# A change to a kernel

A Trainium2 kernel in raw Bass. Each change is traced through the code before it is run; then its result is given, and at the end why.

## The inputs

From the reference program:

~~~python
D_MODEL = 1024
BATCH = 1
SEQ = 1024
DEPTH = 1
HEAD_DIM = 64
N_SB_HEADS = 8
N_FOX_HEADS = 8
D_SB = N_SB_HEADS * HEAD_DIM
D_FOX = N_FOX_HEADS * HEAD_DIM
D_MIX = D_SB + D_FOX
D_IN = 3 * D_SB + 3 * D_FOX + D_MIX + N_FOX_HEADS
Q_BLOCK = 128
EPS = 1e-6
kernel_name = "hybrid_stickbreaking_fox_adaln"
_drawn_inputs = setup_inputs
def setup_inputs(seed: int = 0) -> dict:
    key = jax.random.key(seed)
    ks = jax.random.split(key, 12)
    x = jax.random.normal(ks[0], (BATCH, SEQ, D_MODEL), jnp.float32)
    c = jax.random.normal(ks[1], (BATCH, D_MODEL), jnp.float32)
    w_ada = jax.random.normal(ks[2], (DEPTH, D_MODEL, 3 * D_MODEL), jnp.float32) * (0.1 * D_MODEL ** -0.5)
    b_ada = jax.random.normal(ks[3], (DEPTH, 3 * D_MODEL), jnp.float32) * 0.02
    g_norm = 1.0 + 0.02 * jax.random.normal(ks[4], (DEPTH, D_MODEL), jnp.float32)
    w_in = jax.random.normal(ks[5], (DEPTH, D_MODEL, D_IN), jnp.float32) * (D_MODEL ** -0.5)
    b_f = (jnp.linspace(1.0, 6.0, N_FOX_HEADS, dtype=jnp.float32)[None, :]
           + 0.1 * jax.random.normal(ks[6], (DEPTH, N_FOX_HEADS), jnp.float32))
    g_grp = 1.0 + 0.02 * jax.random.normal(ks[7], (DEPTH, D_MIX), jnp.float32)
    w_out = jax.random.normal(ks[8], (DEPTH, D_MIX, D_MODEL), jnp.float32) * (D_MIX ** -0.5)
    g_final = 1.0 + 0.02 * jax.random.normal(ks[9], (D_MODEL,), jnp.float32)
    return {"x": x, "c": c, "w_ada": w_ada, "b_ada": b_ada, "g_norm": g_norm,
            "w_in": w_in, "b_f": b_f, "g_grp": g_grp, "w_out": w_out, "g_final": g_final}
def setup_inputs(seed=0):
    import zlib
    import numpy as np
    out = dict(_drawn_inputs(seed))
    spreads = {}
    factors = {'g_norm': 3.303, 'g_grp': 5.587, 'g_final': 2.848}
    for name, (base, spread) in spreads.items():
        noise = np.random.default_rng([zlib.crc32(name.encode()), seed]).standard_normal(out[name].shape)
        drawn = base * np.exp(spread * noise) if base else spread * noise
        out[name] = __import__('jax').numpy.asarray(drawn.astype(out[name].dtype))
    for name, factor in factors.items():
        out[name] = (out[name] * factor).astype(out[name].dtype)
    return out
~~~

## The kernel

This version passes the check below. Parts that the changes do not touch are left out, as marked.

~~~python
from contextlib import ExitStack
import numpy as np
import concourse.bass as bass
from concourse import mybir
def hybrid_trunk_kernel(nc, x, c, w_ada_t, b_ada_cols, g_norm_cols, w_in, b_f_col, g_grp_cols, w_out, g_final,
                        identity, out):
    fp32 = mybir.dt.float32
    fp32r = mybir.dt.float32r
    bf16 = mybir.dt.bfloat16
    ALU = mybir.AluOpType
    ACT = mybir.ActivationFunctionType
    P = 128
    SEQ, D = x.shape
    HD = 64
    DC = D // P
    TB = SEQ // P
    HALF = 512
    NHALF = SEQ // HALF
    N_TYPE = 512
    PAIRS = 2 * N_TYPE // P
    STEPS = 2 * TB
    UNITS = PAIRS * STEPS
# ... lines 23 to 37 left out
    def numbered(events):
        return {e: i + 1 for i, e in enumerate(events)}
    blocks = [(0, "q"), (0, "k"), (0, "v"), (-1, "f")]
# ... lines 41 to 46 left out
    units = [(0, "q", 0), (0, "k", 0), (0, "q", 1), (0, "k", 1)]
    units += [(p, kind, h) for p, kind in blocks[2:] for h in range(NHALF)]
    block_no = {b: i for i, b in enumerate(blocks)}
    unit_no = {u: i for i, u in enumerate(units)}
    def w_columns(p, kind):
# ... lines 52 to 54 left out
        base = 6 * N_TYPE + t * N_TYPE if kind == "g" else (3 * t + "qkv".index(kind)) * N_TYPE
        return w_in[:, base + P * j:base + P * (j + 1)], P
    all_units = list(range(UNITS))
    S_PIECE = numbered([(g, j) for g in all_units for j in range(len(pieces(g)))])
    SB_PIECE = numbered([(g, j) for g in all_units if is_sb(g) for j in range(len(pieces(g)))])
    FX_PIECE = numbered([(g, j) for g in all_units if not is_sb(g) for j in range(len(pieces(g)))])
# ... lines 61 to 85 stand in the diff
    wo_tiles = w_out.rearrange("(m p) n -> m p n", p=P)
    ctx = ExitStack()
    with ctx:
        def sb(name, shape, dt=fp32):
            return ctx.enter_context(nc.sbuf_tensor(name, shape, dt))
# ... lines 91 to 96 stand in the diff
        h_hi = sb("h_hi", [P, DC, SEQ], fp32r)
        h_lo = sb("h_lo", [P, DC, SEQ], fp32r)
        w_raw = sb("w_raw", [P, DC, P])
        w_hi = sb("w_hi", [P, 2, DC, P], fp32r)
        w_lo = sb("w_lo", [P, 2, DC, P], fp32r)
        stacks = sb("stacks", [P, 2, 2, 3, SEQ], fp32r)
        v_stack = sb("v_stack", [P, 2, 2, TB, P], fp32r)
        pt_hi = sb("pt_hi", [P, TB, 2 * P], fp32r)
        pt_lo = sb("pt_lo", [P, TB, 2 * P], fp32r)
        work = sb("work", [P, 9, SEQ])
        U = [work[:, 0, :], work[:, 1, :]]
        R = [work[:, 2, :], work[:, 3, :]]
        CUM = [work[:, 4, :], work[:, 5, :]]
# ... lines 110 to 115 stand in the diff
        mask_f = sb("mask_f", [P, 2, P])
        mask_bf = sb("mask_bf", [P, 2, P], bf16)
        ones = sb("ones", [P, 1])
        small = sb("small", [P, 192])
# ... lines 120 to 122 left out
        g_grp_sb = small[:, 56:64]
# ... lines 124 to 127 left out
        rms_y = small[:, 112:128]
# ... lines 129 to 134 left out
        row_inv = small[:, 172:174]
        bf_neg = small[0:8, 174:175]
        psum = ctx.enter_context(nc.psum_tensor("psum", [P, 8, 512], fp32))
        PROJ = [psum[:, 0, :], psum[:, 1, :]]
        SCORE = [psum[:, 2, :], psum[:, 3, :], psum[:, 4, :]]
        TRANS = [psum[:, 5, :], psum[:, 6, :]]
# ... lines 141 to 152 left out
        s_rn = sem("s_rn")
# ... lines 154 to 161 left out
        s_wraw = sem("s_wraw")
        s_whi = sem("s_whi")
        s_wlo = sem("s_wlo")
        s_proj = sem("s_proj")
        s_phi = sem("s_phi")
        s_plo = sem("s_plo")
# ... lines 168 to 171 left out
        s_score = sem("s_score")
# ... lines 173 to 178 left out
        s_prob = sem("s_prob")
        s_t = sem("s_t")
        s_thi = sem("s_thi")
        s_tfree = sem("s_tfree")
        s_pv = sem("s_pv")
        s_pvs = sem("s_pvs")
        s_pvd = sem("s_pvd")
# ... lines 186 to 210 stand in the diff
            return XBANK[n] if n < 8 else XBANK[2 + (n - 8) % 6]
        def w_slot(b):
            return b % 2
        def y_parts(m):
# ... lines 215 to 228 stand in the diff
            sp.dma_start(CUM[0], c[0:1, :].partition_broadcast(P)).then_inc(s_c, 16)
            for t in range(4):
                sp.dma_start(work[:, t, :], x_tiles[t]).then_inc(s_x[t], 16)
            def load_w(b):
                p, kind = blocks[b]
                src, n = w_columns(p, kind)
# ... lines 235 to 243 stand in the diff
                if n >= 4:
                    sp.wait_ge(s_ada, n - 3)
                sp.dma_start(work[:, WA_SLOT[n % 4], :], ada_tiles[n]).then_inc(s_wa[n % 4], 16)
# ... lines 247 to 249 left out
            for t in range(4):
                sp.dma_start(work[:, t, :], x_tiles[4 + t]).then_inc(s_x[t], 16)
            load_w(2)
            def load_gate(n):
                sp.dma_start(work[:, n % 4, :], ada_tiles[2 * DC + n]).then_inc(s_wg[n % 4], 16)
# ... lines 255 to 262 left out
            sp.wait_ge(s_gate, 1)
            sp.dma_start(gate_dram.rearrange("a (b p) -> p (a b)", p=P), a_cols,
# ... lines 265 to 295 stand in the diff
                if i == 3 and p % 2 == 0:
                    sp.wait_ge(s_cum, 16)
                    if p >= 2:
# ... lines 299 to 321 stand in the diff
            pool.wait_ge(s_mask, 1)
            nc.gpsimd.affine_select(out=mask_f[:, 0, :], in_=mask_f[:, 0, :], compare_op=ALU.is_gt, fill=MASKED,
# ... lines 324 to 326 left out
            def split_w(b):
                if b >= 2:
                    pool.wait_ge(s_proj, unit_no[blocks[b - 2] + (1,)] + 1)
                pool.wait_ge(s_wraw, 16 * (b + 1))
                nc.gpsimd.tensor_scalar(w_hi[:, w_slot(b)], w_raw[:], 1.0, 1.0, ALU.mult, ALU.mult).then_inc(s_whi, 1)
# ... lines 332 to 343 stand in the diff
                pool.wait_ge(s_hf, n + 1)
                th, d = n // DC, n % DC
                cols = slice(th * HALF, (th + 1) * HALF)
                nc.gpsimd.tensor_tensor(h_lo[:, d, cols], CUM[1][:, (n % 2) * HALF:(n % 2 + 1) * HALF],
                                        h_hi[:, d, cols].bitcast(fp32), ALU.subtract).then_inc(s_hlo, 1)
# ... lines 349 to 370 left out
            for g in range(UNITS):
# ... lines 372 to 374 left out
                if g + 1 < UNITS and not is_sb(g + 1):
                    fx_probs(g + 1)
                if g + 2 < UNITS and is_sb(g + 2):
                    sb_probs(g + 2)
# ... lines 379 to 393 stand in the diff
            act.dma_start(b_ada_sb, b_ada_cols).then_inc(s_const, 16)
            act.dma_start(g_norm_sb, g_norm_cols).then_inc(s_const, 16)
            act.dma_start(g_grp_sb, g_grp_cols).then_inc(s_const, 16)
            act.dma_start(b_f_sb, b_f_col).then_inc(s_const, 16)
            act.wait_ge(s_c, 16)
            nc.scalar.activation(CUM[1], CUM[0], ACT.Sigmoid).then_inc(s_csig, 1)
# ... lines 400 to 416 left out
            def proj_out(u):
# ... lines 418 to 422 left out
                if kind == "q":
                    nc.scalar.activation(stacks[0:HD, st, 0, 0, cols], bank[0:HD, :], ACT.Copy, scale=SCALE)
                    nc.scalar.activation(stacks[0:HD, st, 1, 0, cols], bank[HD:P, :], ACT.Copy,
                                         scale=SCALE).then_inc(s_phi, 1)
                elif kind == "k":
                    for a in range(2):
                        src = bank[a * HD:(a + 1) * HD, :]
                        nc.scalar.activation(stacks[0:HD, st, a, 1, cols], src, ACT.Copy)
                        last = nc.scalar.activation(stacks[HD:P, st, a, 1, cols], src, ACT.Copy)
                    last.then_inc(s_phi, 1)
                elif kind == "v":
                    if p >= 2:
                        act.wait_ge(s_tfree, T_ITEM["SS", p - 2, 0])
# ... lines 436 to 450 stand in the diff
                        bank = SCORE[(S_PIECE[g, j] - 1) % 3][:, 0:e - a]
                        nc.scalar.activation(U[g % 2][:, a:e], bank, ACT.Sigmoid)
                        nc.scalar.activation(R[g % 2][:, a:e], bank, ACT.Sigmoid, scale=-1.0).then_inc(s_sig, 1)
# ... lines 454 to 465 left out
            def vt_out(p):
                for j in range(2):
# ... lines 468 to 473 left out
                    last.then_inc(s_thi, 1)
            def pt_out(g):
                for j, (a, e) in enumerate(tgroups(g)):
                    n = T_ITEM["T", g, j]
                    act.wait_ge(s_t, n)
                    if j == 0 and g % 2 == 0 and g >= 2:
                        act.wait_ge(s_pv, g // 2)
                    bank = TRANS[(n - 1) % 2][:, 0:(e - a) * P].rearrange("p (b q) -> p b q", q=P)
                    nc.scalar.activation(pt_hi[:, a:e, (g % 2) * P:(g % 2 + 1) * P], bank,
# ... lines 483 to 507 stand in the diff
            for n in range(DC):
# ... lines 509 to 518 left out
            act.wait_ge(s_phi, 2 * N_FIRST)
            nc.scalar.activation(CUM[1][0:8, :], CUM[1][0:8, :], ACT.Exp, scale=-1.0).then_inc(s_fa, 1)
            act.wait_ge(s_fa, 1)
            nc.scalar.activation(CUM[1][0:8, :], CUM[1][0:8, :], ACT.Ln, bias=1.0).then_inc(s_fa, 1)
            act.wait_ge(s_ada, 3 * DC)
            scores_out(0)
            scores_out(1)
# ... lines 526 to 540 stand in the diff
                    vt_out(p)
                pt_out(g)
                if g + 2 < UNITS:
# ... lines 544 to 549 stand in the diff
            act.wait_ge(s_pv, GROUPS)
# ... lines 551 to 556 left out
        def _(dve):
# ... lines 558 to 619 left out
            def proj_out(u):
# ... lines 621 to 627 left out
                if kind == "q":
# ... lines 629 to 632 left out
                    last.then_inc(s_plo, 1)
                elif kind == "k":
                    for a in range(2):
                        for half in range(2):
                            last = nc.vector.tensor_tensor(
                                stacks[half * HD:(half + 1) * HD, st, a, 2, cols], bank[a * HD:(a + 1) * HD, :],
# ... lines 639 to 646 stand in the diff
                        dve.wait_ge(s_f, 1)
                    nc.vector.tensor_scalar(G_T[0:8, cols], bank[0:8, :], -1.0, bf_neg, ALU.mult,
                                            ALU.add).then_inc(s_plo, 1)
            def p_col(p):
                return (p % 2) * (PAIRS // 2) + p // 2
# ... lines 652 to 663 left out
                dve.wait_ge(s_t, T_ITEM["T", g - 2, len(tgroups(g - 2)) - 1])
# ... lines 665 to 705 left out
            def pt_out(g):
                for j, (a, e) in enumerate(tgroups(g)):
                    n = T_ITEM["T", g, j]
                    dve.wait_ge(s_thi, T_HI["T", g, j])
                    bank = TRANS[(n - 1) % 2][:, 0:(e - a) * P].rearrange("p (b q) -> p b q", q=P)
                    q0 = (g % 2) * P
                    nc.vector.tensor_tensor(pt_lo[:, a:e, q0:q0 + P], bank, pt_hi[:, a:e, q0:q0 + P].bitcast(fp32),
                                            ALU.subtract).then_inc(s_tfree, 1)
            def split_y(m, source):
                hi, lo = y_parts(m)
                n = Y_SPLIT[m]
# ... lines 717 to 734 stand in the diff
            proj_out(0)
# ... lines 736 to 758 left out
            nc.vector.tensor_tensor_scan(CUM[0][0:8, :], G_T[0:8, :], CUM[1][0:8, :], 0.0, ALU.add,
                                         ALU.add).then_inc(s_f, 2)
            scores_out(0)
            scores_out(1)
            for g in range(UNITS):
                p, i = g // STEPS, g % STEPS
                if g + 1 < UNITS and not is_sb(g + 1):
                    inverse_sum(g + 1)
                u = 2 * N_FIRST + 8 * p + i // 2
                if g % 2 == 0 and g >= 2:
# ... lines 769 to 784 stand in the diff
                    proj_out(u)
# ... lines 786 to 820 stand in the diff
            def final_norm(t):
# ... lines 822 to 839 stand in the diff
            pe.wait_ge(s_xn, 4)
            def transpose_x(n):
# ... lines 842 to 845 left out
                for t in range(4):
                    last = nc.tensor.transpose(psum[:, x_piece_bank(n), t * P:(t + 1) * P],
                                               work[:, t, d * P:(d + 1) * P], ident[:])
                last.then_inc(s_xt, 1)
# ... lines 850 to 899 left out
            def transpose_v(p):
                pe.wait_ge(s_phi, unit_no[p, "v", 1] + 1)
                for j in range(2):
# ... lines 903 to 906 left out
                    last.then_inc(s_t, 1)
            def transpose_probs(g):
                pe.wait_ge(s_prob, g + 1)
                for j, (a, e) in enumerate(tgroups(g)):
                    bank = next_bank(("T", g, j))
                    for k in range(a, e):
                        last = nc.tensor.transpose(bank[:, (k - a) * P:(k - a + 1) * P],
                                                   U[g % 2][:, k * P:(k + 1) * P], ident[:])
                    last.then_inc(s_t, 1)
# ... lines 916 to 923 stand in the diff
                g = 2 * q + 1
                pe.wait_ge(s_tfree, T_ITEM["T", g, len(tgroups(g)) - 1])
                if q >= 1:
                    pe.wait_ge(s_pvd, q)
                for k in range(qb + 2):
                    c0 = 0 if k <= qb else P
                    for n, src in enumerate((pt_hi, pt_lo)):
# ... lines 931 to 962 stand in the diff
                transpose_x(n)
# ... lines 964 to 974 left out
            for g in range(UNITS):
                p, i = g // STEPS, g % STEPS
# ... lines 977 to 1003 stand in the diff
    def columns(v):
        return np.ascontiguousarray(np.asarray(v).reshape(-1, 128).T)
# ... lines 1006 to 1027 left out
~~~

## The check

Each version is built for the chip and then run in the instruction-level simulator with its race detector on. The run must end, and the outputs must be finite and agree with the reference within bounds. A version can fail by a data race, a semaphore race, a deadlock, NaN or inf, wrong values, a read of memory that it has not written, or a refusal by the build. The simulator fills memory that was never written with NaN and refuses most reads of bytes that still belong to an earlier tile.

## Change 1, to the kernel above

~~~diff
--- before.py
+++ after.py
@@ -61,25 +61,33 @@
     SB_UNIT = numbered([g for g in all_units if is_sb(g)])
     FX_UNIT = numbered([g for g in all_units if not is_sb(g)])
     piece_list = list(S_PIECE)
+    def squares_step(p):
+        return 3 if p == PAIRS - 1 else 4
     t_items = []
     for g in all_units + [UNITS]:
         p, i = g // STEPS, g % STEPS
         if g < UNITS and i == 0:
             t_items += [("V", p, 0), ("V", p, 1)]
-        if p >= 1 and i == (4 if g < UNITS else 0) or g == UNITS:
+        if g == UNITS or p >= 1 and i == squares_step(p):
             t_items.append(("SS", p - 1, 0))
         if g < UNITS:
             t_items += [("T", g, j) for j in range(len(tgroups(g)))]
     T_ITEM = numbered(t_items)
     T_HI = numbered([e for e in t_items if e[0] != "SS"])
     LO_UNITS = numbered([u for u in units if u[1] != "v"])
-    Y_ORDER = [6, 0, 2, 4, 1, 3, 5, 7]
-    Y_SPLIT = numbered(Y_ORDER)
-    Y_AT = {1: 6, 2: 0, 3: 2, 4: 4, 5: 1, 6: 3, 8: 5}
-    Y_LOADS = [0, 2, 4, 1, 3, 5]
     LAST = PAIRS - 1
-    WO_FROM = 4
-    OP_FROM = STEPS - TB
+    Y_SPLIT = numbered([LAST - 1, LAST])
+    jobs = [("w", h, m) for h in range(NHALF) for m in range(DC)]
+    jobs += [("y", h, m) for m in range(LAST - 1) for h in range(NHALF)]
+    job_steps = [(p, i) for p in (1, 3) for i in (1, 2, 4, 5, 7, 8, 10, 11)]
+    job_steps += [(LAST - 2, i) for i in (1, 2, 3, 5, 6, 7, 9, 10, 11, 12)] + [(LAST, 0), (LAST, 1)]
+    JOB_AT = dict(zip(job_steps, range(len(jobs))))
+    JOBS_BY = {p: sum(q <= p for q, _ in job_steps) for p in range(-1, PAIRS)}
+    sb_units = [(t + a, h) for t in range(0, TB, 2) for h in range(2) for a in range(2)]
+    SB_FROM = 4
+    SB_AT = {i: range((i - SB_FROM) * len(sb_units) // (STEPS - SB_FROM),
+                      (i - SB_FROM + 1) * len(sb_units) // (STEPS - SB_FROM)) for i in range(SB_FROM, STEPS)}
+    SB_NO = numbered(sb_units)
     x_tiles = x.rearrange("(t p) d -> t p d", p=P)
     out_tiles = out.rearrange("(t p) d -> t p d", p=P)
     ada_tiles = w_ada_t.rearrange("(n p) k -> n p k", p=P)
@@ -91,6 +99,8 @@
         def sem(name):
             return ctx.enter_context(nc.semaphore(name))
         y_dram = nc.dram_tensor("y_scratch", (PAIRS, P, SEQ), fp32, kind="Internal").ap()
+        y_split_dram = nc.dram_tensor("y_split_scratch", (PAIRS, P, 2, SEQ), fp32, kind="Internal").ap()
+        w_split_dram = nc.dram_tensor("w_split_scratch", (NHALF, 2, P, DC, HALF), fp32, kind="Internal").ap()
         c_dram = nc.dram_tensor("forget_scratch", (8, SEQ), fp32, kind="Internal").ap()
         sb_dram = nc.dram_tensor("sb_out_scratch", (TB, P, D), fp32, kind="Internal").ap()
         gate_dram = nc.dram_tensor("gate_scratch", (1, D), fp32, kind="Internal").ap()
@@ -110,6 +120,7 @@
         VT = work[:, 6, :]
         O_T = work[:, 7, :]
         G_T = work[:, 8, :]
+        gate_half = sb("gate_half", [P, HALF])
         o_shift = sb("o_shift", [P, 2, 2 * P])
         ident = sb("ident", [P, P])
         ident_bf = sb("ident_bf", [P, P], bf16)
@@ -186,25 +197,32 @@
         s_y = sem("s_y")
         s_sq = sem("s_sq")
         s_yst = sem("s_yst")
-        s_yld = [sem(f"s_yld{i}") for i in range(4)]
         s_yhi = sem("s_yhi")
         s_ylo = sem("s_ylo")
-        s_zst = sem("s_zst")
-        s_zld = [sem(f"s_zld{i}") for i in range(2)]
+        s_grow = sem("s_grow")
+        s_jld = [sem(f"s_jld{i}") for i in range(2)]
+        s_jsc = sem("s_jsc")
+        s_jhi = sem("s_jhi")
+        s_jlo = sem("s_jlo")
+        s_jst = [sem(f"s_jst{i}") for i in range(2)]
+        s_ypl = [sem(f"s_ypl{i}") for i in range(PAIRS - 2)]
+        s_wol = [sem(f"s_wol{i}") for i in range(4)]
+        s_zx = sem("s_zx")
+        s_zst = [sem(f"s_zst{i}") for i in range(TB - 2)]
+        s_zld = [sem(f"s_zld{i}") for i in range(TB - 2)]
         s_wg = [sem(f"s_wg{i}") for i in range(4)]
         s_id = sem("s_id")
         s_gate = sem("s_gate")
         s_gst = sem("s_gst")
         s_row = sem("s_row")
         s_op = sem("s_op")
+        s_opb = sem("s_opb")
         s_osb = sem("s_osb")
-        s_ofx = sem("s_ofx")
-        s_gated = sem("s_gated")
         s_fin = sem("s_fin")
         s_fsq = sem("s_fsq")
         s_done = sem("s_done")
         s_xr = [sem(f"s_xr{i}") for i in range(2)]
-        s_store = [sem(f"s_store{i}") for i in range(3)]
+        s_store = [sem(f"s_store{i}") for i in range(TB)]
         block = ctx.enter_context(nc.Block())
         XBANK = [0, 1, 2, 3, 4, 5, 6, 7]
         def x_piece_bank(n):
@@ -215,14 +233,21 @@
             kind, j = m % 2, m // 2
             if kind == 0 and j < 3:
                 flat = stacks[:, 0, :, :, :].rearrange("p h s n -> p (h s) n")
-                return flat[:, 2 * j, :], flat[:, 2 * j + 1, :]
+                return flat[:, 2 * j + 1, :], flat[:, 2 * j, :]
             if kind == 0:
                 flat = v_stack[:, 0, :, :, :].rearrange("p h b n -> p h (b n)")
                 return flat[:, 0, :], flat[:, 1, :]
             if j < 2:
                 return tuple(w[:, j].rearrange("p c n -> p (c n)") for w in (w_hi, w_lo))
-            return stacks[:, 1, j - 2, 0, :], stacks[:, 1, j - 2, 1, :]
-        RES = [work[:, 2, :], work[:, 3, :], work[:, 6, :]]
+            return stacks[:, 1, j - 2, 1, :], stacks[:, 1, j - 2, 0, :]
+        w_flat = w_raw[:].rearrange("p c n -> p (c n)")
+        GATE_LAST = w_flat
+        Z = [VT, G_T]
+        X_SB = R
+        RES = [CUM[0], R[0], R[1], U[1], O_T, U[0], VT, G_T]
+        SQUARES = U[0]
+        def gate_of(p):
+            return GATE_LAST if p == LAST else G_T
         WA_SLOT = [6, 7, 8, 5]
         @block.sync
         def _(sp):
@@ -235,9 +260,6 @@
                 if b >= 1:
                     sp.wait_ge(s_wlo, b)
                 sp.dma_start(w_raw[:, :, 0:n], src.rearrange("(c p) n -> p c n", p=P)).then_inc(s_wraw, 16)
-            def load_wo(m):
-                sp.wait_ge(s_wlo, len(blocks) + m)
-                sp.dma_start(w_raw[:].rearrange("p c n -> p (c n)"), wo_tiles[m]).then_inc(s_wraw, 16)
             for n in range(2 * DC):
                 if n == 3:
                     sp.wait_ge(s_cact, 1)
@@ -265,31 +287,63 @@
                          allow_slow_non_contiguous=True).then_inc(s_gst, 16)
             sp.wait_ge(s_f, 4)
             sp.dma_start(c_dram, CUM[0][0:8, :]).then_inc(s_cum, 16)
-            def store_sb(t):
-                sp.wait_ge(s_osb, t + 1)
-                sp.dma_start(sb_dram[t], VT).then_inc(s_zst, 16)
-            def load_y(k):
-                if k == 0:
-                    sp.wait_ge(s_prob, LAST * STEPS)
-                if k >= 2:
-                    sp.wait_ge(s_ylo, Y_SPLIT[Y_LOADS[k - 2]])
-                sp.wait_ge(s_yst, 16 * (LAST - 1))
-                sp.dma_start(R[k % 2], y_dram[Y_LOADS[k]]).then_inc(s_yld[k % 2], 16)
+            def load_job(n):
+                kind, half, m = jobs[n]
+                cols = slice(half * HALF, (half + 1) * HALF)
+                slot = n % 2
+                if (n - 1) // DC != n // DC and kind == "w":
+                    sp.wait_ge(s_gst, 16)
+                    if n > 0:
+                        sp.wait_ge(s_jlo, n)
+                    sp.dma_start(gate_half[:], gate_dram[0:1, cols].partition_broadcast(P)).then_inc(s_grow, 16)
+                p = job_steps[n][0]
+                if n == JOBS_BY[p - 1]:
+                    sp.wait_ge(s_prob, p * STEPS)
+                if n >= 2:
+                    sp.wait_ge(s_jst[slot], 16 * (n // 2))
+                if kind == "y":
+                    sp.wait_ge(s_yst, 16 * (m + 1))
+                src = wo_tiles[m] if kind == "w" else y_dram[m]
+                sp.dma_start(R[slot][:, 0:HALF], src[:, cols]).then_inc(s_jld[slot], 16)
+            def store_job(n):
+                kind, half, m = jobs[n]
+                slot = n % 2
+                sp.wait_ge(s_jlo, n + 1)
+                dst = (w_split_dram[half, :, :, m, :].rearrange("s p n -> p s n") if kind == "w"
+                       else y_split_dram[m, :, :, half * HALF:(half + 1) * HALF])
+                sp.dma_start(dst, R[slot].rearrange("p (s n) -> p s n", s=2)).then_inc(s_jst[slot], 16)
+            def load_x_again(t):
+                if t == 0:
+                    for slot in range(2):
+                        sp.wait_ge(s_jst[slot], 16 * len(range(slot, len(jobs), 2)))
+                if t >= 2:
+                    sp.wait_ge(s_zx, SB_NO[t - 2, 1])
+                sp.dma_start(X_SB[t % 2], x_tiles[t]).then_inc(s_xr[t % 2], 16)
+            def store_z(t):
+                sp.wait_ge(s_zx, SB_NO[t, 1])
+                sp.dma_start(sb_dram[t], Z[t % 2]).then_inc(s_zst[t], 16)
+            pending = []
             for g in range(UNITS):
                 p, i = g // STEPS, g % STEPS
                 b = N_FIRST + 4 * p + i // 4 + 1
                 if i % 4 == 0 and b < len(blocks):
                     load_w(b)
+                if (p, i) in JOB_AT:
+                    if len(pending) == 2:
+                        store_job(pending.pop(0))
+                    load_job(JOB_AT[p, i])
+                    pending.append(JOB_AT[p, i])
+                elif pending:
+                    store_job(pending.pop(0))
                 if p == LAST:
-                    if i == 0:
-                        load_y(0)
-                        load_y(1)
-                    if 4 <= i < 8:
-                        load_y(i - 2)
-                    if WO_FROM <= i < WO_FROM + DC:
-                        load_wo(i - WO_FROM)
-                    if i > OP_FROM:
-                        store_sb(i - OP_FROM - 1)
+                    if i == 3:
+                        load_x_again(0)
+                        load_x_again(1)
+                    for n in SB_AT.get(i - 1, ()):
+                        t, h = sb_units[n]
+                        if h == 1 and t < TB - 2:
+                            store_z(t)
+                            load_x_again(t + 2)
                 if i == 2 and 1 <= p < LAST:
                     sp.wait_ge(s_y, p)
                     sp.dma_start(y_dram[p - 1], G_T).then_inc(s_yst, 16)
@@ -299,23 +353,23 @@
                         sp.wait_ge(s_logit, FX_PIECE[p * STEPS - 1, 1])
                     for a in range(2):
                         sp.dma_start(CUM[a], c_dram[p + a:p + a + 1, :].partition_broadcast(P)).then_inc(s_cumb, 16)
-            store_sb(TB - 1)
+            def load_z(t):
+                sp.wait_ge(s_zst[t], 16)
+                sp.dma_start(RES[t], sb_dram[t]).then_inc(s_zld[t], 16)
+            load_z(0)
             sp.wait_ge(s_logit, FX_PIECE[UNITS - 1, 1])
-            sp.wait_ge(s_gst, 16)
-            sp.dma_start(CUM[0], gate_dram[0:1, :].partition_broadcast(P)).then_inc(s_row, 16)
             sp.dma_start(CUM[1], g_final[0:1, :].partition_broadcast(P)).then_inc(s_row, 16)
+            sp.wait_ge(s_zx, len(sb_units))
+            load_z(1)
+            load_z(2)
             sp.wait_ge(s_t, T_ITEM["T", UNITS - 1, 1])
-            sp.wait_ge(s_zst, 16 * TB)
+            load_z(3)
+            sp.wait_ge(s_sq, PAIRS)
+            load_z(4)
+            sp.wait_ge(s_t, T_ITEM["SS", LAST, 0])
+            load_z(5)
             for t in range(TB):
-                if t >= 2:
-                    sp.wait_ge(s_fin, t - 1)
-                sp.dma_start(U[t % 2], sb_dram[t]).then_inc(s_zld[t % 2], 16)
-                if t == 0:
-                    sp.wait_ge(s_sq, PAIRS)
-                    sp.wait_ge(s_ylo, PAIRS)
-                sp.dma_start(work[:, 7 + t % 2, :], x_tiles[t]).then_inc(s_xr[t % 2], 16)
-            for slot in range(3):
-                sp.wait_ge(s_store[slot], 16 * len(range(slot, TB, 3)))
+                sp.wait_ge(s_store[t], 16)
         @block.gpsimd
         def _(pool):
             nc.gpsimd.memset(mask_f[:], 0.0).then_inc(s_mask, 1)
@@ -332,12 +386,42 @@
                 pool.wait_ge(s_whi, b + 1)
                 nc.gpsimd.tensor_tensor(w_lo[:, w_slot(b)], w_raw[:], w_hi[:, w_slot(b)].bitcast(fp32),
                                         ALU.subtract).then_inc(s_wlo, 1)
-            def split_wo(m):
-                n = len(blocks) + m
-                pool.wait_ge(s_whi, n + 1)
-                raw = w_raw[:].rearrange("p c n -> p (c n)")
-                nc.gpsimd.tensor_tensor(h_lo[:, m, :], raw, h_hi[:, m, :].bitcast(fp32),
-                                        ALU.subtract).then_inc(s_wlo, 1)
+            def do_job(n):
+                kind, half, m = jobs[n]
+                slot = n % 2
+                piece, hi = R[slot][:, 0:HALF], R[slot][:, HALF:2 * HALF]
+                pool.wait_ge(s_jld[slot], 16 * (n // 2 + 1))
+                if kind == "w":
+                    pool.wait_ge(s_grow, 16 * (half + 1))
+                    nc.gpsimd.tensor_tensor(piece, piece, gate_half[:], ALU.mult).then_inc(s_jsc, 1)
+                    pool.wait_ge(s_jsc, n + 1)
+                nc.gpsimd.tensor_scalar(hi.bitcast(fp32r), piece, 1.0, 1.0, ALU.mult, ALU.mult).then_inc(s_jhi, 1)
+                pool.wait_ge(s_jhi, n + 1)
+                nc.gpsimd.tensor_tensor(piece.bitcast(fp32r), piece, hi, ALU.subtract).then_inc(s_jlo, 1)
+            def load_y_parts(m):
+                for slot in range(2):
+                    pool.wait_ge(s_jst[slot], 16 * (2 * m + 2 + 2 * DC) // 2)
+                if m % 2 == 0:
+                    flat = stacks[:, 0, :, :, :].rearrange("p h s n -> p (h s) n")
+                    pool.dma_start(flat[:, m:m + 2, :], y_split_dram[m]).then_inc(s_ypl[m], 16)
+                elif m < 4:
+                    hi, lo = y_parts(m)
+                    pool.dma_start(lo, y_split_dram[m, :, 0, :]).then_inc(s_ypl[m], 16)
+                    pool.dma_start(hi, y_split_dram[m, :, 1, :]).then_inc(s_ypl[m], 16)
+                else:
+                    pool.dma_start(stacks[:, 1, 0, 0:2, :], y_split_dram[m]).then_inc(s_ypl[m], 16)
+            def load_wo(kind, half):
+                rows = slice(kind * DC // 2, (kind + 1) * DC // 2)
+                cols = slice(half * HALF, (half + 1) * HALF)
+                pool.dma_start(h_lo[:, rows, cols], w_split_dram[half, 0, :, rows, :]).then_inc(s_wol[2 * kind + half], 16)
+                pool.dma_start(h_hi[:, rows, cols], w_split_dram[half, 1, :, rows, :]).then_inc(s_wol[2 * kind + half], 16)
+            def add_x(n):
+                t, h = sb_units[n]
+                cols = slice(h * HALF, (h + 1) * HALF)
+                pool.wait_ge(s_osb, n + 1)
+                pool.wait_ge(s_xr[t % 2], 16 * (t // 2 + 1))
+                nc.gpsimd.tensor_tensor(Z[t % 2][:, cols], Z[t % 2][:, cols], X_SB[t % 2][:, cols],
+                                        ALU.add).then_inc(s_zx, 1)
             split_w(0)
             split_w(1)
             for n in range(2 * DC):
@@ -379,15 +463,36 @@
                 b = N_FIRST + 4 * p + i // 4 + 1
                 if i % 4 == 0 and b < len(blocks):
                     split_w(b)
-                if p == LAST and WO_FROM <= i < WO_FROM + DC:
-                    split_wo(i - WO_FROM)
+                if p == LAST and i == 0:
+                    pool.wait_ge(s_score, S_PIECE[LAST * STEPS - 1, 1])
+                    for m in (0, 2, 4):
+                        load_y_parts(m)
+                before = (p, i - 1)
+                if before in JOB_AT:
+                    do_job(JOB_AT[before])
+                if p == LAST:
+                    if i == 2:
+                        pool.wait_ge(s_proj, unit_no[p, "g", 0] + 1)
+                        load_wo(0, 0)
+                    if i == 4:
+                        pool.wait_ge(s_proj, unit_no[p, "g", 1] + 1)
+                        load_wo(0, 1)
+                    if i == 7:
+                        load_y_parts(1)
+                        load_y_parts(3)
+                        load_wo(1, 0)
+                    if i == 8:
+                        load_wo(1, 1)
+                    if i == 9:
+                        pool.wait_ge(s_score, S_PIECE[LAST * STEPS + TB - 1, 1])
+                        load_y_parts(5)
+                    for n in SB_AT.get(i - 1, ()):
+                        add_x(n)
+            for n in SB_AT[STEPS - 1]:
+                add_x(n)
             pool.wait_ge(s_pvd, GROUPS)
-            pool.wait_ge(s_zst, 16 * TB)
-            nc.gpsimd.tensor_tensor(VT, O_T, O_T, ALU.mult).then_inc(s_sq, 1)
-            pool.wait_ge(s_row, 32)
-            for t in range(TB - 1):
-                pool.wait_ge(s_ofx, t + 1)
-                nc.gpsimd.tensor_tensor(RES[t % 3], RES[t % 3], CUM[0], ALU.mult).then_inc(s_gated, 1)
+            pool.wait_ge(s_t, T_ITEM["T", UNITS - 1, 1])
+            nc.gpsimd.tensor_tensor(SQUARES, O_T, O_T, ALU.mult).then_inc(s_sq, 1)
         @block.scalar
         def _(act):
             act.dma_start(ident[:], identity).then_inc(s_id, 16)
@@ -436,15 +541,18 @@
                     nc.scalar.activation(VT[:, cols], bank, ACT.Copy).then_inc(s_phi, 1)
                 elif kind == "g":
                     if p == LAST:
-                        act.wait_ge(s_ylo, Y_SPLIT[LAST - 1])
+                        act.wait_ge(s_wlo, len(blocks))
                     elif p >= 1:
                         act.wait_ge(s_yst, 16 * p)
-                    nc.scalar.activation(G_T[:, cols], bank, ACT.Sigmoid).then_inc(s_phi, 1)
+                    nc.scalar.activation(gate_of(p)[:, cols], bank, ACT.Sigmoid).then_inc(s_phi, 1)
                 else:
                     nc.scalar.activation(CUM[1][0:8, cols], bank[0:8, :], ACT.Abs, bias=b_f_sb).then_inc(s_phi, 1)
             def scores_out(g):
                 for j, (a, e) in enumerate(pieces(g)):
                     if is_sb(g):
+                        if j == 0 and g % STEPS < 2 and JOBS_BY[g // STEPS - 1] > 0:
+                            n = JOBS_BY[g // STEPS - 1]
+                            act.wait_ge(s_jst[g % 2], 16 * len(range(g % 2, n, 2)))
                         if j == 0 and g >= 2:
                             act.wait_ge(s_t, T_ITEM["T", g - 2, len(tgroups(g - 2)) - 1])
                         act.wait_ge(s_score, S_PIECE[g, j])
@@ -483,25 +591,23 @@
                                          ACT.Copy).then_inc(s_thi, 1)
             def store(t):
                 act.wait_ge(s_done, t + 1)
-                act.dma_start(out_tiles[t], RES[t % 3]).then_inc(s_store[t % 3], 16)
+                act.dma_start(out_tiles[t], RES[t]).then_inc(s_store[t], 16)
             def final_square(t):
                 act.wait_ge(s_fin, t + 1)
-                nc.scalar.activation(pt_hi[:].rearrange("p a n -> p (a n)")[:, (t % 2) * D:(t % 2 + 1) * D], RES[t % 3],
+                nc.scalar.activation(pt_hi[:].rearrange("p a n -> p (a n)")[:, (t % 2) * D:(t % 2 + 1) * D], RES[t],
                                      ACT.Square, accum_out=ss_x[:, t:t + 1]).then_inc(s_fsq, 1)
                 act.wait_ge(s_rv, 5 + t)
                 nc.scalar.activation(row_sum[:, t % 2:t % 2 + 1], row_max[:, t % 2:t % 2 + 1],
                                      ACT.Sqrt).then_inc(s_rs, 1)
-            def wo_hi(m):
-                if m == 0:
-                    act.wait_ge(s_proj, len(units))
-                act.wait_ge(s_wraw, 16 * (len(blocks) + m + 1))
-                nc.scalar.activation(h_hi[:, m, :], w_raw[:].rearrange("p c n -> p (c n)"),
-                                     ACT.Copy).then_inc(s_whi, 1)
-            def sb_part_out(t):
-                act.wait_ge(s_op, t + 1)
-                if t >= 1:
-                    act.wait_ge(s_zst, 16 * t)
-                nc.scalar.activation(VT.rearrange("p (a n) -> p a n", a=2), psum[:, 0:2, :], ACT.Copy,
+            def sb_part_out(n):
+                t, h = sb_units[n]
+                act.wait_ge(s_opb, n + 1)
+                if h == 0 and t >= 2:
+                    act.wait_ge(s_zst[t - 2], 16)
+                if n == 0:
+                    act.wait_ge(s_rn, 3 * 5)
+                    act.wait_ge(s_ylo, Y_SPLIT[LAST - 1])
+                nc.scalar.activation(Z[t % 2][:, h * HALF:(h + 1) * HALF], PROJ[n % 2], ACT.Copy,
                                      scale=rms_y[:, t:t + 1]).then_inc(s_osb, 1)
             x_squares(0)
             act.wait_ge(s_acol, 3)
@@ -526,15 +632,9 @@
             for g in range(UNITS):
                 p, i = g // STEPS, g % STEPS
                 u = 2 * N_FIRST + 8 * p + i // 2
-                if p == LAST and i == 5:
+                if p == LAST and i == squares_step(p) + 1:
                     act.wait_ge(s_rv, 3)
                     nc.scalar.activation(rms_s[:, 0:TB], rms_v[:, 0:TB], ACT.Sqrt).then_inc(s_rs, 1)
-                if p == LAST and WO_FROM <= i < WO_FROM + DC:
-                    wo_hi(i - WO_FROM)
-                if p == LAST and i >= OP_FROM:
-                    if i == OP_FROM:
-                        act.wait_ge(s_rn, 3 * 5)
-                    sb_part_out(i - OP_FROM)
                 if g % 2 == 0 and g >= 2:
                     values_out(g // 2 - 1)
                 if i == 0:
@@ -544,6 +644,9 @@
                     scores_out(g + 2)
                 if i % 2 == 1 and u < len(units):
                     proj_out(u)
+                if p == LAST:
+                    for n in SB_AT.get(i, ()):
+                        sb_part_out(n)
             values_out(GROUPS - 1)
             act.wait_ge(s_rv, 4)
             nc.scalar.activation(rms_s[:, TB:2 * TB], rms_v[:, TB:2 * TB], ACT.Sqrt).then_inc(s_rs, 1)
@@ -639,8 +742,9 @@
                                 stacks[0:HD, st, a, 1, cols].bitcast(fp32), ALU.subtract)
                     last.then_inc(s_plo, 1)
                 elif kind == "g":
-                    nc.vector.scalar_tensor_tensor(out=G_T[:, cols], in0=bank, scalar=g_grp_sb[:, p_col(p):p_col(p) + 1],
-                                                   in1=G_T[:, cols], op0=ALU.mult, op1=ALU.mult).then_inc(s_plo, 1)
+                    gate = gate_of(p)[:, cols]
+                    nc.vector.scalar_tensor_tensor(out=gate, in0=bank, scalar=g_grp_sb[:, p_col(p):p_col(p) + 1],
+                                                   in1=gate, op0=ALU.mult, op1=ALU.mult).then_inc(s_plo, 1)
                 else:
                     if th == 0:
                         nc.vector.tensor_scalar(bf_neg, b_f_sb, -1.0, None, ALU.mult).then_inc(s_f, 1)
@@ -717,18 +821,6 @@
                 nc.vector.tensor_copy(hi, source).then_inc(s_yhi, 1)
                 dve.wait_ge(s_yhi, n)
                 nc.vector.tensor_tensor(lo, source, hi.bitcast(fp32), ALU.subtract).then_inc(s_ylo, 1)
-            def early_y(m):
-                if m == LAST - 1:
-                    dve.wait_ge(s_y, LAST)
-                    split_y(m, G_T)
-                    return
-                k = Y_LOADS.index(m)
-                dve.wait_ge(s_yld[k % 2], 16 * (k // 2 + 1))
-                if m == 1:
-                    dve.wait_ge(s_proj, len(units))
-                if m == 5:
-                    dve.wait_ge(s_score, S_PIECE[LAST * STEPS + TB - 1, 1])
-                split_y(m, R[k % 2])
             for n in range(DC):
                 h_piece(n)
             normalise_x(1)
@@ -769,16 +861,17 @@
                     values_out(g // 2 - 1)
                 if i == 0:
                     vt_out(p)
-                if i == 4 and p >= 1:
+                if p >= 1 and i == squares_step(p):
                     squares_out(p - 1)
                     if p == LAST:
                         dve.wait_ge(s_tfree, T_ITEM["SS", LAST - 1, 0])
                         mean_square(rms_v[:, 0:TB], ss_o[:, 0:TB], N_TYPE)
-                if p == LAST and i == 6:
+                if p == LAST and i == squares_step(p) + 1:
                     inverse_root(rms_y[:, 0:TB], rms_v[:, 0:TB], rms_s[:, 0:TB], rms_t[:, 0:TB], 3)
                 pt_out(g)
-                if p == LAST and i in Y_AT:
-                    early_y(Y_AT[i])
+                if p == LAST and i == 1:
+                    dve.wait_ge(s_y, LAST)
+                    split_y(LAST - 1, G_T)
                 if g + 2 < UNITS:
                     scores_out(g + 2)
                 if i % 2 == 1 and u < len(units):
@@ -786,35 +879,24 @@
             values_out(GROUPS - 1)
             dve.wait_ge(s_pvd, GROUPS)
             dve.wait_ge(s_plo, LO_UNITS[LAST, "g", 1])
-            nc.vector.tensor_tensor(G_T, G_T, O_T, ALU.mult).then_inc(s_y, 1)
+            nc.vector.tensor_tensor(GATE_LAST, GATE_LAST, O_T, ALU.mult).then_inc(s_y, 1)
             dve.wait_ge(s_y, PAIRS)
-            split_y(LAST, G_T)
+            split_y(LAST, GATE_LAST)
             squares_out(LAST)
             dve.wait_ge(s_tfree, T_ITEM["SS", LAST, 0])
             mean_square(rms_v[:, TB:2 * TB], ss_o[:, TB:2 * TB], N_TYPE)
             dve.wait_ge(s_rv, 4)
             inverse_root(rms_y[:, TB:2 * TB], rms_v[:, TB:2 * TB], rms_s[:, TB:2 * TB], rms_t[:, TB:2 * TB], 4)
             def add_parts(t):
-                slot = t % 2
-                dve.wait_ge(s_op, TB + t + 1)
-                dve.wait_ge(s_zld[slot], 16 * (t // 2 + 1))
-                if t == 2:
-                    dve.wait_ge(s_tfree, T_ITEM["SS", LAST, 0])
-                if t >= 3:
-                    dve.wait_ge(s_store[t % 3], 16 * (t // 3))
-                nc.vector.scalar_tensor_tensor(out=RES[t % 3].rearrange("p (a n) -> p a n", a=2),
-                                               in0=psum[:, 2 * (t % 4):2 * (t % 4) + 2, :],
-                                               scalar=rms_y[:, TB + t:TB + t + 1],
-                                               in1=U[slot].rearrange("p (a n) -> p a n", a=2), op0=ALU.mult,
-                                               op1=ALU.add).then_inc(s_ofx, 1)
-                if t == TB - 1:
-                    dve.wait_ge(s_ofx, TB)
-                    dve.wait_ge(s_gated, TB - 1)
-                    nc.vector.tensor_tensor(RES[t % 3], RES[t % 3], CUM[0], ALU.mult).then_inc(s_gated, 1)
-            def add_residual(t):
-                dve.wait_ge(s_gated, t + 1)
-                dve.wait_ge(s_xr[t % 2], 16 * (t // 2 + 1))
-                nc.vector.tensor_tensor(RES[t % 3], RES[t % 3], work[:, 7 + t % 2, :], ALU.add).then_inc(s_fin, 1)
+                dve.wait_ge(s_op, t + 1)
+                if t < TB - 2:
+                    dve.wait_ge(s_zld[t], 16)
+                elif t == TB - 2:
+                    dve.wait_ge(s_zx, len(sb_units))
+                tile = RES[t].rearrange("p (a n) -> p a n", a=2)
+                nc.vector.scalar_tensor_tensor(out=tile, in0=psum[:, 2 * (t % 4):2 * (t % 4) + 2, :],
+                                               scalar=rms_y[:, TB + t:TB + t + 1], in1=tile, op0=ALU.mult,
+                                               op1=ALU.add).then_inc(s_fin, 1)
             def mean_of_tile(t):
                 dve.wait_ge(s_fsq, t + 1)
                 mean_square(row_max[:, t % 2:t % 2 + 1], ss_x[:, t:t + 1], D)
@@ -822,18 +904,16 @@
                 slot = t % 2
                 inverse_root(row_inv[:, slot:slot + 1], row_max[:, slot:slot + 1], row_sum[:, slot:slot + 1],
                              neg_max[:, slot:slot + 1], 5 + t)
-                nc.vector.scalar_tensor_tensor(out=RES[t % 3], in0=RES[t % 3], scalar=row_inv[:, slot:slot + 1],
+                nc.vector.scalar_tensor_tensor(out=RES[t], in0=RES[t], scalar=row_inv[:, slot:slot + 1],
                                                in1=CUM[1], op0=ALU.mult, op1=ALU.mult).then_inc(s_done, 1)
-            dve.wait_ge(s_row, 32)
-            for t in range(TB + 2):
-                if t >= 2:
-                    mean_of_tile(t - 2)
+            dve.wait_ge(s_row, 16)
+            for t in range(TB + 1):
+                if t >= 1:
+                    mean_of_tile(t - 1)
                 if t < TB:
                     add_parts(t)
-                if 1 <= t <= TB:
-                    add_residual(t - 1)
-                if t >= 2:
-                    final_norm(t - 2)
+                if t >= 1:
+                    final_norm(t - 1)
         @block.tensor
         def _(pe):
             pe.wait_ge(s_id, 16)
@@ -916,8 +996,9 @@
             def sum_squares(p):
                 pe.wait_ge(s_sq, p + 1)
                 bank = next_bank(("SS", p, 0))
+                squares = SQUARES if p == LAST else VT
                 for t in range(TB):
-                    last = nc.tensor.matmul(bank[:, t:t + 1], VT[:, t * P:(t + 1) * P], ones[:], start=True, stop=True)
+                    last = nc.tensor.matmul(bank[:, t:t + 1], squares[:, t * P:(t + 1) * P], ones[:], start=True, stop=True)
                 last.then_inc(s_t, 1)
             def values(q):
                 p, a, qb = unit(2 * q)
@@ -931,32 +1012,45 @@
                         last = nc.tensor.matmul(OUT[:, c0:2 * P], v_stack[:, p % 2, a, k, :], src[:, k, c0:2 * P],
                                                 start=(k == 0 and n == 0), stop=(k == qb + 1 and n == 1))
                 last.then_inc(s_pv, 1)
-            def out_proj(t, kind, pairs):
-                bank = 2 * (t % 4) if kind == 1 else 0
-                if kind == 0 and t == 0:
-                    pe.wait_ge(s_wlo, len(blocks) + PAIRS // 2)
-                    pe.wait_ge(s_ylo, Y_SPLIT[4])
-                    pe.wait_ge(s_plo, LO_UNITS[LAST, "g", 1])
-                if kind == 0 and t >= 1:
-                    pe.wait_ge(s_osb, t)
-                if kind == 1 and pairs[0] == 0 and t == 0:
-                    pe.wait_ge(s_wlo, len(blocks) + DC)
-                    pe.wait_ge(s_ylo, Y_SPLIT[5])
-                    pe.wait_ge(s_osb, TB)
-                if kind == 1 and pairs[0] == 0 and t >= 4:
-                    pe.wait_ge(s_ofx, t - 3)
-                if kind == 1 and pairs[-1] == PAIRS // 2 - 1 and t == 0:
-                    pe.wait_ge(s_ylo, Y_SPLIT[LAST])
+            def out_products(bank, kind, t, half, pairs):
                 for j in pairs:
                     m = kind * (PAIRS // 2) + j
                     hi, lo = y_parts(2 * j + kind)
                     yh, yl = hi[:, t * P:(t + 1) * P], lo[:, t * P:(t + 1) * P]
+                    cols = slice(half * HALF, (half + 1) * HALF)
                     for k, (y_, w_) in enumerate(((yh, h_hi), (yh, h_lo), (yl, h_hi))):
-                        for half in range(2):
-                            last = nc.tensor.matmul(psum[:, bank + half, :], y_,
-                                                    w_[:, m, half * HALF:(half + 1) * HALF],
-                                                    start=(j == 0 and k == 0),
-                                                    stop=(j == PAIRS // 2 - 1 and k == 2))
+                        last = nc.tensor.matmul(psum[:, bank, :], y_, w_[:, m, cols], start=(j == 0 and k == 0),
+                                                stop=(j == PAIRS // 2 - 1 and k == 2))
+                return last
+            def sb_part(n):
+                t, half = sb_units[n]
+                if n == 0:
+                    pe.wait_ge(s_ylo, Y_SPLIT[LAST - 1])
+                    for m in (0, 2, 4):
+                        pe.wait_ge(s_ypl[m], 16)
+                    pe.wait_ge(s_wol[0], 32)
+                if n == 2:
+                    pe.wait_ge(s_wol[1], 32)
+                if n < 2:
+                    pe.wait_ge(s_plo, LO_UNITS[LAST, "g", n])
+                else:
+                    pe.wait_ge(s_osb, n - 1)
+                out_products(n % 2, 0, t, half, range(PAIRS // 2)).then_inc(s_opb, 1)
+            def fx_part(t, pairs):
+                if pairs[0] == 0:
+                    if t == 0:
+                        for m in (1, 3):
+                            pe.wait_ge(s_ypl[m], 32)
+                        pe.wait_ge(s_ypl[5], 16)
+                        pe.wait_ge(s_wol[2], 32)
+                        pe.wait_ge(s_wol[3], 32)
+                        pe.wait_ge(s_osb, len(sb_units))
+                    if t >= 4:
+                        pe.wait_ge(s_fin, t - 3)
+                if pairs[-1] == PAIRS // 2 - 1 and t == 0:
+                    pe.wait_ge(s_ylo, Y_SPLIT[LAST])
+                for half in range(2):
+                    last = out_products(2 * (t % 4) + half, 1, t, half, pairs)
                 if pairs[-1] == PAIRS // 2 - 1:
                     last.then_inc(s_op, 1)
             for n in range(DC):
@@ -977,27 +1071,28 @@
                 u = 2 * N_FIRST + 8 * p + i // 2
                 if u < len(units) and (p + 1 < PAIRS or i < 4):
                     proj(u, (i % 2) * DC // 2, (i % 2 + 1) * DC // 2)
-                if p == LAST and i >= OP_FROM:
-                    out_proj(i - OP_FROM, 0, range(PAIRS // 2))
+                if p == LAST:
+                    for n in SB_AT.get(i, ()):
+                        sb_part(n)
                 if g + 2 < UNITS:
                     scores(g + 2)
                 if g % 2 == 0 and g >= 2:
                     values(g // 2 - 1)
                 if i == 0:
                     transpose_v(p)
-                if i == 4 and p >= 1:
+                if p >= 1 and i == squares_step(p):
                     sum_squares(p - 1)
                 transpose_probs(g)
             values(GROUPS - 1)
-            out_proj(0, 1, range(PAIRS // 2 - 1))
+            fx_part(0, range(PAIRS // 2 - 1))
             pe.wait_ge(s_logit, FX_PIECE[UNITS - 1, 1])
-            out_proj(1, 1, range(PAIRS // 2 - 1))
+            fx_part(1, range(PAIRS // 2 - 1))
             sum_squares(LAST)
             for t in range(2):
-                out_proj(t, 1, [PAIRS // 2 - 1])
+                fx_part(t, [PAIRS // 2 - 1])
             pe.wait_ge(s_tfree, T_ITEM["SS", LAST, 0])
             for t in range(2, TB):
-                out_proj(t, 1, range(PAIRS // 2))
+                fx_part(t, range(PAIRS // 2))
 def kernel(x, c, w_ada, b_ada, g_norm, w_in, b_f, g_grp, w_out, g_final):
     import concourse.bacc as bacc
     from concourse.bass_utils import run_bass_kernel_spmd
~~~

### Trace

1. Hunks in order.
 - Tables: `squares_step` gives 3 for pair 7 and 4 otherwise. There are 28 jobs and 16 `sb_units`; `Y_SPLIT` = {6:1, 7:2}.
 - Memory: two DRAM scratches and `gate_half`. `y_parts` swaps hi and lo; `Z`, `X_SB`, `RES`, `SQUARES` and `GATE_LAST` are aliases.
 - SP: job loads and stores through R, x reloads, z stores, and a rewritten tail of `load_z`.
 - Pool: `do_job`, casting DMAs into stacks, w_hi, w_lo, h_hi and h_lo, `add_x`, and the last squares into U[0].
 - ACT: the last gate goes to w_raw; `sb_part_out` works per half.
 - DVE: the last y is built in w_raw; `add_parts` is in place and gating is removed.
 - PE: `sb_part` and `fx_part` replace `out_proj`.

2. Counts. Pairs 1 and 3 hold 8 job steps each, pair 5 holds 10 and pair 7 holds 2, so 28 = 16 w + 12 y. `JOBS_BY` is 0, 8, 8, 16, 16, 26, 26, 28 for pairs 0 to 7. `SB_AT` gives 4:[0], 5:[1], 6:[2,3], 7:[4], and so on to 15:[14,15]. All 16 are covered.

3. Space, in bytes per partition. h 65536, w_raw 4096, w_hi and w_lo 16384, stacks 49152, v_stack 16384, pt 16384 and work 36864 make 204800. Adding o_shift 2048, gate_half 2048, ident 512, ident_bf 256, mask_f 1024, mask_bf 512, ones 4 and small 768 gives 211972. The Trainium skill's SBUF page leaves about 208 KiB, about 212,800 bytes. It fits by about 800 bytes before padding.

4. Do jobs collide with stick-breaking use of R? Job 0 waits `s_prob` 16. Job 2 (step 4) waits `s_jst[0]` 16, and job 0 was stored at step 3. Before units 32 and 33 ACT waits `s_jst` 64 per slot (8 jobs), and before units 96 and 97 it waits 208 (26 jobs). SP stores 24 and 25 at pair 5 steps 13 and 14, and Pool runs job 25 at step 13, ahead of `sb_probs(96)`. No cycle appears.

5. Is y in DRAM before its job? Jobs 24 and 25 need `s_yst` 80, from the store at pair 5 step 2; they load at steps 11 and 12. Jobs 26 and 27 need 96, stored at pair 6 step 2. The y stores are serialised by ACT's `act.wait_ge(s_yst, 16 * p)`, so partial increments cannot mix.

6. Layout. A job leaves lo in the first half of R and hi in the second. `y_split_dram[m]` is therefore lo, hi, matching `flat[:, 2 * j + 1, :], flat[:, 2 * j, :]`. `load_wo` sends index 0 to h_lo and 1 to h_hi. For m = 0, `16 * (2 * m + 2 + 2 * DC) // 2` is 144, nine stores per slot; for m = 4 it is 208. Loading fp32 DRAM into fp32r tiles is a cast; the DMA page allows that only from GpSimd, and these are `pool.dma_start`.

7. Reuse of operands in pair 7. stacks slot 0 is taken after unit 111's last score piece, and stacks slot 1 head 0 after unit 119's. The h columns 0:512 are taken after g half 0's projection, 512:1024 after half 1's. w_hi and w_lo are taken at step 7, after that second `s_proj` wait. w_raw is overwritten only after `act.wait_ge(s_wlo, len(blocks))`. Each DMA group's count (16 or 32) matches PE's wait.

8. Could the per-half pipeline stall? PE's unit 2 (step 6) needs `s_osb` 1 from ACT step 4, and unit 3 needs 2 from step 5. ACT's unit 4 (step 7) needs `s_zst[0]`: SP step 7, after Pool step 7 adds unit 2, which ACT emitted at step 6. Units 14 and 15 need `s_osb` 13 and 14, from ACT steps 13 and 14. The chain advances. On ACT and DVE, `s_rv` 3 comes from DVE step 3, the square root from ACT step 4, and the inverse root from DVE step 4, so the `s_rn` 15 wait at the end of ACT step 4 is met.

9. VT and G_T as `Z`. The `s_rn` 15 wait follows the sum of squares of pair 6, so VT is free. `act.wait_ge(s_ylo, Y_SPLIT[LAST - 1])` frees G_T. Later reuse waits `s_zst[t-2]`, one semaphore per store.

10. The tail, slot by slot. CUM[0] is loaded before the final `s_logit` wait. The loads put head a in CUM[a], and `s_zx` 12, waited by SP at step 13, lies behind PE's wait for unit 123's probabilities. If the logits read CUM[a] by head, that is closed; those lines are left out. R[0] and R[1] wait `s_zx` 16. U[1] waits for the last transposes. U[0] waits for `T_ITEM["SS", LAST, 0]`, after PE has read `SQUARES`.

11. O_T is RES[4]. SP runs `sp.wait_ge(s_sq, PAIRS)` then `load_z(4)`, a DMA write of all of work[:, 7]. Who still reads O_T? Pool reads it in `tensor_tensor(SQUARES, O_T, O_T, ALU.mult).then_inc(s_sq, 1)`, and `s_sq` 8 covers that. DVE reads it too, in `nc.vector.tensor_tensor(GATE_LAST, GATE_LAST, O_T, ALU.mult).then_inc(s_y, 1)`.

12. Is the DVE read ordered before the DMA by another route? Pool's squares wait `s_pvd` GROUPS and the last `s_t`; DVE's product waits `s_pvd` GROUPS and `s_plo`. Both become ready after the same event, and neither waits for the other. SP's other waits (`s_zst[4]`, `s_zx`, `s_logit`, last T) all stem from work that does not follow the product. SP never waits `s_y` 8 or `s_ylo` 2 here. The removed block did have `sp.wait_ge(s_ylo, PAIRS)` beside the `s_sq` wait, before loading x into work[:, 7]; that wait closed exactly this read.

13. Does timing close it? The GPSIMD page has Pool slower than DVE on two-input elementwise work, so DVE probably finishes first and the numbers may come out right. That is duration, not ordering. A detector working from semaphore order should see the read of O_T and the DMA write as unordered.

14. Remaining places. `fx_part(0)` waits `s_osb` 16 before banks 0 and 1, `s_logit` precedes banks 2 and 3, and `s_tfree` precedes 4 to 7. Tiles from t = 4 wait `s_fin` t-3. Tiles 6 and 7 wait `s_zx` 16. `s_row` is 16 for one load. Gate folded into w_out and x added once give the same sum.

15. Weighing. The arithmetic, counts and waits trace clean except for one edge. The DMA of z tile 4 into O_T has no wait on DVE's last product, since the `s_ylo` wait was dropped. No deadlock or build fault comes ahead of it, so the forecast is a data race on O_T.

Verdict before the run: it fails with a data race (chance of passing: 21 in 100).

### Result

The version failed with a data race.

~~~text
RaceCondition: Single-core race (core 0)
WRITE(work) without proper synchronization with prior op READ(work) which is DVE instruction #898, but this WRITE is only synchronized with DVE instructions through #897. The current op is SDMA packets on HWDGE queue of SP (qSPDynamicHW) engines 0,1,2,3,4,5,6,7,8,9,10,11,12,13,14,15 (#159 on engine 0).
Prior Instruction I-4337 : DVE TensorTensor wait:S[s_plo]>=50 out=[dt.float32@w_raw_set:[[1024, 128], [1, 1024]]] in=[dt.float32@w_raw_set:[[1024, 128], [1, 1024]], dt.float32@work_set+7168:[[9216, 128], [1, 1024]]] op=AluOpType.mult  update:S[s_y]++1
Current Instruction I-373 :  SP DMACopy wait:S[s_zst4]>=16 out=[dt.float32@work_set+7168:[[9216, 128], [1, 1024]]] in=[dt.float32@sb_out_scratch_set+524288:[[1024, 128], [1, 1024]]] queue=qSPDynamicHW mode=Copy oob_is_err=True cce_op=AluOpType.bypass single_packet=False ant_dge_precooked=True  update:S[s_zld4]+=16
~~~

## Trying a fix

Steps 11 and 12 found this: I-4337, DVE #898, reads O_T at `work` offset 7168, while I-373 writes it in `load_z(4)` knowing DVE only through #897. SP must wait for the product itself; its `s_y` increment, number `PAIRS`, supplies exactly that, while Pool's wait stays.

~~~diff
--- before.py
+++ after.py
@@ -366,4 +366,5 @@
             load_z(3)
             sp.wait_ge(s_sq, PAIRS)
+            sp.wait_ge(s_y, PAIRS)
             load_z(4)
             sp.wait_ge(s_t, T_ITEM["SS", LAST, 0])
~~~

The eighth `s_y` increment comes from the product that reads O_T, and `s_sq` 8 still covers Pool's read. The product waits only for `s_pvd` and `s_plo`, so no cycle with SP arises, and no space is added. The later load into U[0] has its own wait through PE. The remaining risk is a second race in the tail, in U[0] or the final tiles, that the stop hid; the printed waits there trace clean. Chance of passing: 86 in 100.

The patched version passed the check.

The pass confirms that the wait closes the race on `O_T` and that no second race, in U[0] or the final tiles, lay behind it; it was not run on a chip. The patch cures the fault, because `s_y` reaches `PAIRS` only with the product. Nothing of the change is undone. The wait before `load_z(4)` is the order that was missing. What is given up is only SP's freedom to start `load_z(5)`, which stands behind it, before that product. No other printed place needs the same repair.

## Why change 1 failed

The rule that decides the case is the one the message applies: a DMA may overwrite a tile only when every read of its old contents by an instruction of another engine is ordered before the write, by a direct wait or through a further engine. The Trainium skill's architecture page agrees that engines meet only at semaphores. Before the change, `sp.wait_ge(s_ylo, PAIRS)` stood before the load into the same slice, and that count came after the product.

On a chip the missing order is real: if DVE lags, the last pair is gated with z data and the output is wrong. Pool's slower two-input work and the DMA's fixed cost make that rare, but neither is an order. Not run on a chip.

The trace in hindsight. Steps 11 and 12 decided it and hold: the two readers of `O_T`, one of them covered by `s_sq`, and the dropped `s_ylo` wait found in the removed block. The recounts hold too: 211972 bytes, 28 jobs, `s_jst` 64 and 208, `s_zx` 12 at SP step 13. Step 13 rightly refused to treat Pool's slower speed as an order. Step 10 rested on left-out logit lines for which head reads `CUM[a]`; the patched version keeps those loads, and its run found no race there. The build accepted the memory and the run ended, which agrees with steps 3 and 8.

To carry over. When a tail is rewritten so that a DMA refills a tile in place, list every engine that still reads the tile and find, for each, a wait that orders the DMA after its last read, directly or through another engine. Check the waits of the removed block in particular, since one reader's semaphore does not cover a second reader on another engine unless its increment is ordered after the second reader's read.
